# A change to a kernel

A Trainium2 kernel in raw Bass. Each change is traced through the code before it is run; then its result is given, and at the end why.

## The inputs

From the reference program:

~~~python
D_MODEL = 1024
BATCH = 1
SEQ = 512
DEPTH = 2
CHUNK = 64
N_MIXERS = 2
HEAD_DIM_GDN = 128
N_HEADS_GDN = D_MODEL // HEAD_DIM_GDN
GDN_DIM = N_HEADS_GDN * HEAD_DIM_GDN
CONV_K = 4
HEAD_DIM_FOX = 64
N_HEADS_FOX = D_MODEL // HEAD_DIM_FOX
FOX_DIM = N_HEADS_FOX * HEAD_DIM_FOX
Q_BLOCK = 128
N_GROUPS = 4
EXPERTS_PER_GROUP = 8
TOP_K = 2
D_EXPERT = D_MODEL // 4
EPS = 1e-6
kernel_name = 'hybrid_gdn_fox_hmoe_adaln'
_drawn_inputs = setup_inputs
def setup_inputs(seed: int = 0) -> dict:
    key = jax.random.key(seed)
    ks = jax.random.split(key, 24)
    nrm = lambda k, shape, s: jax.random.normal(k, shape, jnp.float32) * s
    n_a = (DEPTH + 1) // N_MIXERS
    n_b = DEPTH // N_MIXERS
    gdn_in = 4 * GDN_DIM + 2 * N_HEADS_GDN
    fox_in = 4 * FOX_DIM + N_HEADS_FOX
    dt = jnp.exp(jax.random.uniform(ks[7], (n_a, N_HEADS_GDN), jnp.float32,
                                    minval=math.log(1e-3), maxval=math.log(1e-1)))
    return {
        'x': nrm(ks[0], (BATCH, SEQ, D_MODEL), 1.0),
        'c': nrm(ks[1], (BATCH, D_MODEL), 1.0),
        'ada_w': nrm(ks[2], (DEPTH, D_MODEL, 6 * D_MODEL), 0.5 * D_MODEL ** -0.5),
        'ada_b': nrm(ks[3], (DEPTH, 6 * D_MODEL), 0.02),
        'gdn_w_in': nrm(ks[4], (n_a, D_MODEL, gdn_in), D_MODEL ** -0.5),
        'gdn_conv': nrm(ks[5], (n_a, CONV_K, 3 * GDN_DIM), CONV_K ** -0.5),
        'gdn_a_log': jnp.log(jax.random.uniform(ks[6], (n_a, N_HEADS_GDN), jnp.float32, minval=1.0, maxval=16.0)),
        'gdn_dt_bias': dt + jnp.log(-jnp.expm1(-dt)),
        'gdn_norm': 1.0 + nrm(ks[8], (n_a, HEAD_DIM_GDN), 0.02),
        'gdn_w_out': nrm(ks[9], (n_a, GDN_DIM, D_MODEL), GDN_DIM ** -0.5),
        'fox_w_in': nrm(ks[10], (n_b, D_MODEL, fox_in), D_MODEL ** -0.5),
        'fox_b_f': 3.0 + nrm(ks[11], (n_b, N_HEADS_FOX), 0.5),
        'fox_q_norm': 1.0 + nrm(ks[12], (n_b, HEAD_DIM_FOX), 0.02),
        'fox_k_norm': 1.0 + nrm(ks[13], (n_b, HEAD_DIM_FOX), 0.02),
        'fox_w_out': nrm(ks[14], (n_b, FOX_DIM, D_MODEL), FOX_DIM ** -0.5),
        'moe_w_group': nrm(ks[15], (DEPTH, D_MODEL, N_GROUPS), D_MODEL ** -0.5),
        'moe_b_group': nrm(ks[16], (DEPTH, N_GROUPS), 0.01),
        'moe_w_router': nrm(ks[17], (DEPTH, D_MODEL, N_GROUPS * EXPERTS_PER_GROUP), D_MODEL ** -0.5),
        'moe_b_router': nrm(ks[18], (DEPTH, N_GROUPS * EXPERTS_PER_GROUP), 0.01),
        'moe_w_gate_up': nrm(ks[19], (DEPTH, N_GROUPS, EXPERTS_PER_GROUP, D_MODEL, 2 * D_EXPERT), D_MODEL ** -0.5),
        'moe_w_down': nrm(ks[20], (DEPTH, N_GROUPS, EXPERTS_PER_GROUP, D_EXPERT, D_MODEL), D_EXPERT ** -0.5),
        'final_norm': 1.0 + nrm(ks[21], (D_MODEL,), 0.02),
    }
def setup_inputs(seed=0):
    import zlib
    import numpy as np
    out = dict(_drawn_inputs(seed))
    spreads = {}
    factors = {'gdn_norm': 6.449,
     'fox_b_f': 21.624,
     'fox_q_norm': 33.433,
     'fox_k_norm': 30.823,
     'moe_b_group': 30.096,
     'moe_b_router': 26.563,
     'final_norm': 7.515}
    for name, (base, spread) in spreads.items():
        noise = np.random.default_rng([zlib.crc32(name.encode()), seed]).standard_normal(out[name].shape)
        drawn = base * np.exp(spread * noise) if base else spread * noise
        out[name] = __import__('jax').numpy.asarray(drawn.astype(out[name].dtype))
    for name, factor in factors.items():
        out[name] = (out[name] * factor).astype(out[name].dtype)
    return out
~~~

## The kernel

This version passes the check below. Parts that the changes do not touch are left out, as marked.

~~~python
from contextlib import ExitStack
import numpy as np
import concourse.bass as bass
from concourse import mybir
F32 = mybir.dt.float32
F32R = mybir.dt.float32r
I32 = mybir.dt.int32
ALU = mybir.AluOpType
ACT = mybir.ActivationFunctionType
AX_X = mybir.AxisListType.X
P = 128
T, D = 512, 1024
NT, KD = T // P, D // P
# ... lines 14 to 23 left out
ADA_HEADS = 5
# ... lines 25 to 61 left out
def ds(i, n):
    return bass.ds(i, n)
class Link:
    def __init__(self, eng, sem, passed=None):
        self.eng, self.sem, self.base, self.k, self.passed = eng, sem, 0, 0, passed
# ... lines 67 to 83 left out
def build(nc, x, rows, ada_w, ada_b, gdn_w, gdn_ab, gdn_a_log, gdn_dt_bias, gdn_w_out,
          fox_w, fox_f, fox_b_f, fox_w_out, moe_rout_w, moe_rout_b, moe_w_gate_up, moe_w_down, final_norm, out):
    ctx = ExitStack()
    with ctx:
# ... lines 88 to 93 left out
        def sem(name):
            return ctx.enter_context(nc.semaphore(name))
# ... lines 96 to 123 left out
        before = sb("before", [P, P])
# ... lines 125 to 174 left out
        OT = cv(KD, T)
        after_ot = cv.at
        cv = Carve(after_ot)
        hrow = [cv(D) for _ in range(2)]
        sq_junk = cv(D)
        ymul = cv(512)
        def first_item(a):
            rows_of = lambda slot: Wr[:, slot].rearrange("p k n -> p (k n)")
            return (rows_of(1), rows_of(3), arena, Dr[:].rearrange("p s n -> p (s n)"))[a // 2][:, (a % 2) * 2048:(a % 2) * 2048 + 2048]
        cv = Carve(after_ot)
        cin = [cv(T + CONV - 1) for _ in range(2)]
        cv.at += 2
        qkv_at = cv.at
        qkv = [cv(T) for _ in range(3)]
        q_and_k = arena[:, qkv_at:qkv_at + 2 * T].rearrange("p (m t) -> p m t", m=2)
        sqq = cv(T)
        egB, dT = cv(T), cv(T)
        qg, qkT, aT, Xi = cv(T), cv(T), cv(T), cv(T)
        vb, kwn, kdec_k = cv(T), cv(T), cv(T)
        XiT, Pp = cv(T), cv(T)
        nt = [None] + [cv(T) for _ in range(LEVELS - 1)]
        vnew = cv(2, P)
        S = cv(P)
# ... lines 198 to 204 stand in the diff
        qkr = [cv(T) for _ in range(2)]
        sqr = [cv(T) for _ in range(2)]
        vT, eg, sgate, qh, kh = (cv(T) for _ in range(5))
        vS = cv(NT, P)
        cbS = cv(2, T)
        offs = [0, 128, 384, 768]
        cbT = [cv(1280) for _ in range(2)]
        sS = [cv(T) for _ in range(2)]
        pS = [cv(T) for _ in range(2)]
        pT = [cv(T) for _ in range(2)]
        cumn = cv(T)
        lf, tf1, tf2 = pS[0][:, 0:NT * 2 * H], sS[0][:, 0:NT * 2 * H], sS[1][:, 0:NT * 2 * H]
        mx, nmx, rsum = cv(8), cv(8), cv(8)
        rinv = cv(8)
        cv = Carve(7680)
        xg = [cv(D // 2) for _ in range(4)]
        xgT = [cv(4, P) for _ in range(2)]
        sg = [cv(P) for _ in range(2)]
        ac = [cv(P) for _ in range(2)]
        acT = [cv(P) for _ in range(2)]
        yo = [cv(512) for _ in range(2)]
        place = cv(2 * NT, P)
        tables_at = cv.at
# ... lines 228 to 242 left out
        both = cv((NT + 1) * NE)
# ... lines 244 to 278 left out
        PS = [ctx.enter_context(nc.psum_tensor(f"PS{i}", [P, 512], F32)) for i in range(8)]
# ... lines 280 to 290 left out
        ada_part, first_rows_ok = sem("ada_part"), sem("first_rows_ok")
        h_mod, ab_ps = sem("h_mod"), sem("ab_ps")
        ada_ps, ada_rowok = sem("ada_ps"), sem("ada_rowok")
        ada_out = sems("ada_out", 2)
        bc_in = sem("bc_in")
        gate_in = sem("gate_in")
        mix_w = sems("mix_w", 2)
        moe_w = sems("moe_w", 4) + [ada_in[0]]
        moe_w_from = (0, 0, 0, 0, 16 * 6 * ADA_HEADS)
        moe_d = sems("moe_d", 2) + [small_in, small2_in, ada_in[1]]
        moe_d_from = (0, 0, 16 * 4, 16 * 6, 16 * 4 * ADA_HEADS)
        n_rs, n_h, n_tr, n_ta, n_tb = sem("n_rs"), sem("n_h"), sem("n_tr"), sem("n_ta"), sem("n_tb")
        h_hi, h_lo = sem("h_hi"), sem("h_lo")
        w_hi, w_lo, w_lo_pool = sem("w_hi"), sem("w_lo"), sem("w_lo_pool")
        x_out = sem("x_out")
        proj_ps = sem("proj_ps")
        ev_pj = sem("ev_pj")
        conv_ok = sem("conv_ok")
        sq_ok = sem("sq_ok")
        decay_ps, decay_act, decay_dve = sem("decay_ps"), sem("decay_act"), sem("decay_dve")
        row_ok, gb_ps = sem("row_ok"), sem("gb_ps")
        rk_ok = sem("rk_ok")
        diff_ok, dT_ok, egb_ok = sem("diff_ok"), sem("dT_ok"), sem("egb_ok")
        qg_ok = sem("qg_ok")
# ... lines 315 to 321 stand in the diff
        fs_ps, fr_ok, qkh_ok = sem("fs_ps"), sem("fr_ok"), sem("qkh_ok")
        sqr_ok = sem("sqr_ok")
        vt_ps, vs_ok, sgt_ok = sem("vt_ps"), sem("vs_ok"), sem("sgt_ok")
        cum_out, cb_in, cbt_ok = sem("cum_out"), sem("cb_in"), sem("cbt_ok")
        sc_ps, sc_ok, pr_ok, pn_ok, pt_ps, pt_ok, pv_ps = (sem(n) for n in ("sc_ps", "sc_ok", "pr_ok", "pn_ok", "pt_ps", "pt_ok", "pv_ps"))
        on_ok = sem("on_ok")
        r_ps, r_e, r_both, r_rank, r_pos, idx_ok = (sem(n) for n in ("r_ps", "r_e", "r_both", "r_rank", "r_pos", "idx_ok"))
        hr_out = sems("hr_out", 2)
        y_in = ada_first
        slots_ps = sem("slots_ps")
        fin_ok = sem("fin_ok")
        M = {n: sem(f"moe_{n}") for n in ("xt_ps", "xt", "gu_ps", "sg", "ac", "at_ps", "at", "dn_ps", "yo", "cp_g", "cp_s")}
        M["xg"] = sems("moe_xg", 4)
        M["y"] = sems("moe_y", 2)
        M["done"] = sem("moe_done")
        more_free = sem("more_free")
        more_pe, more_dve, more_act = sem("more_pe"), sem("more_dve"), sem("more_act")
        more_cp = sems("more_cp", 2)
        more_xg = [sems(f"more_xg{i}_", 2) for i in range(2)]
        more_up, more_down, more_y = sems("more_up", 2), sems("more_down", 2), sems("more_y", 2)
        block = ctx.enter_context(nc.Block())
        t4 = lambda ap: ap.rearrange("p (n j) -> p n j", n=NT)
        over = lambda ap: ap.unsqueeze(2).to_broadcast([P, NT, P])
        @block.sync
        def _(sp):
# ... lines 347 to 353 left out
            def section_loads(w, h, slot, s):
                load(Wr[:, slot].rearrange("p k n -> p (k n)"), w[ds(h, 1)].rearrange("a p n -> p (a n)"), s)
# ... lines 356 to 373 left out
            def expert_load(i, e, slot):
                load(up_rows[slot], moe_w_gate_up[i, ds(e, 1)].rearrange("a p n -> p (a n)"), moe_w[slot])
            def down_load(i, e, slot):
                load(down_w[slot], moe_w_down[i, ds(e, 1)].rearrange("a p n -> p (a n)"), moe_d[slot])
            def ada_loads(d, parts):
                for r in parts:
# ... lines 380 to 385 left out
                    if r % 4 == 0:
                        if item < 4:
                            sp.wait_ge(first_rows_ok, 2)
                        else:
                            sp.wait_ge(ada_rowok, item - 3)
# ... lines 391 to 437 left out
            def experts(i):
# ... lines 439 to 485 left out
                def pair_of(j):
                    return [sp.value_load(item_i[0:1, ds(j * 2 + u, 1)], min_val=0, max_val=NE - 1) for u in range(2)]
                def up_more(e, u):
                    load(more_rows[u], moe_w_gate_up[i, ds(e, 1)].rearrange("a p n -> p (a n)"), more_up[u])
                def down_more(e, u):
                    load(Dr[:, u, :], moe_w_down[i, ds(e, 1)].rearrange("a p n -> p (a n)"), more_down[u])
# ... lines 492 to 530 left out
            def bias_rows(p):
                after(sp, cbt_ok, p * 2)
                load(cbS.rearrange("p a t -> p (a t)"),
                     cum_rows[ds(p * 2, 2), :].rearrange("a t -> (a t)").partition_broadcast(P), cb_in)
# ... lines 535 to 556 left out
        def _(pe):
            pairs = [0, 0]
            mm = nc.tensor.matmul
            tr = nc.tensor.transpose
            def tile(ap, n):
                return ap[:, n * P:n * P + P]
            def half_tile(ap, n):
                return ap[:, n * (P // 2):n * (P // 2) + P // 2]
            def busy(products):
                for _ in range(products):
                    mm(PS[7][:], ident[:], negmask[:, 0:4, :].rearrange("p l j -> p (l j)"), start=True, stop=True)
# ... lines 568 to 578 left out
            def narrow(phase, tiles, w, width):
                for n in tiles:
# ... lines 581 to 583 left out
                    for k in range(KD):
                        last = mm(PS[6][:, n * width:(n + 1) * width], tile(hT[:, k, :], n), w[:, k, :],
# ... lines 586 to 590 left out
            def quarters(bank, w, q):
                for kk in range(2):
                    for j in range(4):
                        last = mm(bank[32 * j:32 * j + 32, 0:ADA_W], cact[:, 2 * q + kk:2 * q + kk + 1].to_broadcast([P, 32]),
# ... lines 595 to 606 left out
            for i in range(2):
                for kk in range(2):
                    at = (2 * i + kk) * 4
                    last = mm(PS[1][:, at:at + 4], ada_acc[:, i, kk * P:kk * P + P], ident[:, 0:P:32], start=True, stop=True)
            last.then_inc(ada_ps, 1)
            for k in range(KD):
                pe.wait_ge(h_mod, k + 1)
                for n in range(NT):
                    last = mm(PS[6][:, n * 2 * H:(n + 1) * 2 * H], tile(hT[:, k, :], n), abW[:, k, :],
                              start=(k == 0 and n == 0), stop=(k == KD - 1 and n == NT - 1))
                last.then_inc(ab_ps, 1)
            def mm3(out_ap, a_hi, a_lo, b_hi, b_lo, k):
                mm(out_ap, a_hi, b_hi, start=(k == 0), stop=False)
                mm(out_ap, a_hi, b_lo, start=False, stop=False)
                return mm(out_ap, a_lo, b_hi, start=False, stop=(k == KD - 1))
# ... lines 622 to 640 left out
            mm(PS[5][:, 0:32], upto[:], la, start=True, stop=True)
            mm(PS[5][:, 32:64], ones[:], la, start=True, stop=True).then_inc(decay_ps, 1)
# ... lines 643 to 653 left out
            def front(d):
                pe.wait_ge(row_ok, d + 1)
                after(pe, ada_rowok, ada_stored(d))
                for n in range(NT):
                    last = mm(tile(PS[2], n), lah[:, n:n + 1].to_broadcast([P, P]), upto[:], start=True, stop=True)
                last.then_inc(gb_ps, 1)
                pe.wait_ge(sq_ok, d * 2 + 1)
                for n in range(NT):
                    last = tr(tile(PS[3], n), tile(qkv[1], n), ident[:])
                last.then_inc(k_ps, 1)
                for n in range(NT):
                    last = mm(PS[4 + n // 2][:, (n % 2) * 256:(n % 2) * 256 + 256].rearrange("p (m t) -> p m t", m=2),
                              tile(qkv[1], n), q_and_k[:, :, n * P:n * P + P], start=True, stop=True)
                    if n % 2 == 1:
                        last.then_inc(kq_ps, 1)
            def delta(d, fill, par, more=True):
                with_ada = not isinstance(d, int) or d < ADA_HEADS
                fill(0, 7)
                pe.wait_ge(xt_ok, d + 1)
                after(pe, ro_ok, d)
                for n in range(NT):
                    last = tr(tile(PS[6], n), tile(XiT, n), ident[:])
                last.then_inc(x1_ps, 1)
                fill(7, 9)
                for l in range(1, LEVELS):
# ... lines 679 to 685 left out
                    for n in range(NT):
                        cols_p = P if l < LEVELS - 1 else P // 2
                        last = mm(PS[4][:, n * P:n * P + cols_p], tile(nt[l], n), Xi[:, n * P:n * P + cols_p], start=True, stop=True)
                    last.then_inc(p_ps, 1)
                    fill(7 + 2 * l, 8 + 2 * l)
                    if with_ada:
                        ada_parts(d, (None, (0, 1), (2,), (3,), (4,), (5,), (6, 7))[l])
                    if l == 2:
                        pe.wait_ge(kd_ok, d + 1)
                        pe.wait_ge(sq_ok, d * 2 + 2)
                        for n in range(NT):
                            last = tr(tile(PS[3], n), tile(qkv[2], n), ident[:])
                        last.then_inc(v_ps, 1)
                    if l > 1:
                        pe.wait_ge(lv_ok, lv - 2)
                    pe.wait_ge(p_ok, d * 6 + l)
                    if l < LEVELS - 1:
                        for n in range(NT):
                            last = mm(packed(half_tile(PS[5], n), l), tile(XiT, n), half_of(tile(Pp, n), l, 0), start=True, stop=True)
                        last.then_inc(lv_ps, 1)
                    for n in range(NT):
                        if l < LEVELS - 1:
                            last = mm(packed(half_tile(PS[6], n), l), tile(Pp, n), half_of(tile(XiT, n), l, 1), start=True, stop=True)
                        else:
                            last = mm(half_tile(PS[6], n)[0:P // 2], Pp[:, n * P:n * P + P // 2], XiT[:, n * P + P // 2:n * P + P],
# ... lines 711 to 737 stand in the diff
                        last = mm(PS[6][:, 0:P], tile(kdec_k, n), vnew[:, n % 2, :], start=True, stop=True)
# ... lines 739 to 745 stand in the diff
                mm(PS[6][:], ones[:], osq, start=True, stop=True).then_inc(sso_ps, 1)
            def out_part(layer, w_sem, ready, fills):
                def fill(a, b):
                    for f in range(2 * (KD - 1) * a // fills, 2 * (KD - 1) * b // fills):
                        u, k = f // (KD - 1), f % (KD - 1)
                        if f == 0:
                            pe.wait_ge(ready, H - 2)
                            pe.wait_ge(w_sem[0], (layer + 1) * MIX_W)
                            out_banks_free(layer, 1)
                        if f == KD - 1:
                            out_banks_free(layer, 0)
                        if f == KD - 2:
                            pe.wait_ge(ready, H - 1)
                        mm(PS[u][:], tile(OT[:, k, :], u), Wr[:, 0, k, :], start=(k == 0), stop=False)
                return fill
            def out_banks_free(layer, less):
                pe.wait_ge(ev_pj if layer == 0 else fev, 4 * H - less)
            project(0, 0, KD, 4 * KD)
            front(0)
            def step(s, slot):
                delta(s - 1, lambda a, b: project(s, slot, a, b), 1 - slot)
            step(1, 1)
            for j in range(2):
# ... lines 769 to 773 left out
            def out_projection(layer, w_sem, ready, ready_n):
                pe.wait_ge(modq_in, 32 * (layer + 1))
                for k in range(KD):
                    last = mm(PS[3][:, 0:NG + NE], modq[:, layer, 0, k:k + 1].to_broadcast([P, P]), routW[:, layer, k, :],
# ... lines 778 to 781 left out
                for nh in range(2):
                    pe.wait_ge(w_sem[nh], (layer + 1) * MIX_W)
                    for n in range(NT):
# ... lines 785 to 787 left out
                        for k in range(KD - 1 if u < 2 else 0, KD):
                            last = mm(PS[u % 2][:], tile(OT[:, k, :], n), Wr[:, nh, k, :], start=(k == 0), stop=(k == KD - 1))
# ... lines 790 to 805 left out
            def experts(i):
# ... lines 807 to 810 left out
                mm(PS[4][:, 0:(NT + 1) * NE], before[:], both, start=True, stop=False)
                for a in range(NT):
                    last = mm(PS[4][:, (a + 1) * NE:(NT + 1) * NE], ones[:],
                              both[:, a * NE:(a + 1) * NE].unsqueeze(1).to_broadcast([P, NT - a, NE]), start=False, stop=(a == NT - 1))
                last.then_inc(r_rank, 1)
                def slot_products(part, c0, c1, cols_of):
                    pe.wait_ge(r_pos, 5 * i + (2 if part == 1 else 2 + part))
                    for u in range(2 * NT):
                        if part == 1 and u == NT:
                            pe.wait_ge(r_pos, 5 * i + 3)
                        last = mm(PS[5][:, 256 + c0:256 + c1], place[:, u, :], cols_of[:, u, 0:c1 - c0], start=(u == 0), stop=(u == 2 * NT - 1))
# ... lines 822 to 829 left out
                def gate_up_parts(out_bank, rows_t, w):
                    for k in range(KD):
                        at = rows_t[:, k % 4, C * (k // 4):C * (k // 4) + C]
                        for g in range(2):
                            last = mm(out_bank[C * g:C * g + C, 0:DE], at, w[:, k, g * DE:g * DE + DE], start=(k == 0), stop=(k == KD - 1))
                    return last
                def down_parts(out_bank, act_t, w):
                    for k in range(2):
                        for g in range(2):
                            last = mm(out_bank[C * g:C * g + C, :], act_t[:, C * k:C * k + C],
                                      w[:, k * D + g * 512:k * D + g * 512 + 512], start=(k == 0), stop=(k == 1))
                    return last
                def gate_up_two(out_bank, rows_t, ws):
                    for k in range(KD):
                        for g in range(2):
                            for b in range(2):
                                at = C * (k // 4) + 32 * b
                                last = mm(out_bank[C * g + 32 * b:C * g + 32 * b + 32, 0:DE], rows_t[:, k % 4, at:at + 32],
                                          ws[b][:, k, g * DE:g * DE + DE], start=(k == 0), stop=(k == KD - 1))
                    return last
                def down_two(out_bank, act_t, ws):
                    for k in range(2):
                        for g in range(2):
                            for b in range(2):
                                at = C * k + 32 * b
                                last = mm(out_bank[C * g + 32 * b:C * g + 32 * b + 32, :], act_t[:, at:at + 32],
# ... lines 856 to 942 left out
            def gate_sums():
                pe.wait_ge(decay_dve, 6)
                w16 = 2 * H
                for n in range(NT):
                    for a in range(n + 1):
                        last = mm(tile(PS[5], n)[0:w16, :], lf[:, a * w16:(a + 1) * w16], (upto if a == n else ones)[:],
# ... lines 949 to 963 left out
            def attend(p, fill):
                for m in range(2):
                    bank = PS[7 - 2 * m]
                    pe.wait_ge(sqr_ok, p * 2 + (m + 1))
                    mm(bank[:], halves_r[:], sqr_hi[:, m, :], start=True, stop=False)
                    mm(bank[:], halves_r[:], sqr_lo[:, m, :], start=False, stop=True).then_inc(fs_ps, 1)
                fill(0, 2)
# ... lines 971 to 974 left out
                fill(2, 7)
                def scores(qt):
# ... lines 977 to 981 left out
                    for a in range(2):
                        mm(PS[2 + a][:, 0:w], tile(qh, qt)[64 * a:64 * a + 64, :], kh[64 * a:64 * a + 64, 0:w],
                           start=True, stop=True).then_inc(sc_ps, 1)
                scores(0)
                for qt in range(NT):
                    fill(*((7, 10), (12, 16), (18, 21), (24, 28))[qt])
# ... lines 988 to 1001 left out
                    fill(*((10, 12), (16, 18), (21, 24), (28, 32))[qt])
# ... lines 1003 to 1005 left out
                    for n in range(qt + 1):
                        for a in range(2):
                            last = mm(tile(PS[6], qt)[64 * a:64 * a + 64, :], vS[:, n, 64 * a:64 * a + 64], tile(pT[a], n),
# ... lines 1009 to 1011 left out
            for k in range(KD + 2):
                if k < KD:
                    mm(PS[6][:, (NT - 1) * 2 * H:NT * 2 * H], tile(hT[:, k, :], NT - 1), fW[:, k, :],
# ... lines 1015 to 1031 left out
        def _(act):
# ... lines 1033 to 1036 left out
            def cp(dst, src):
                return nc.scalar.copy(dst, src)
# ... lines 1039 to 1044 left out
            def weights_hi(slot, pieces):
                for k in pieces:
                    cp(Whi[:, slot * KD + k, :], Wr[:, slot, k, :]).then_inc(w_hi, 1)
            def h_parts(phase):
# ... lines 1049 to 1053 left out
                for k in range(KD):
                    cp(hHi[:, k, :], hT[:, k, :]).then_inc(h_hi, 1)
# ... lines 1056 to 1071 left out
            def take_tile(phase, n):
# ... lines 1073 to 1079 left out
                cp(hT[:, 0:4, n * P:n * P + P], PS[2 + 2 * (n % 2)][:].rearrange("p (k j) -> p k j", k=4)).then_inc(n_ta, 1)
# ... lines 1081 to 1095 left out
            for k in range(KD):
                act.wait_ge(h_mod, k + 1)
                cp(hHi[:, k, :], hT[:, k, :]).then_inc(h_hi, 1)
# ... lines 1099 to 1103 left out
            link(A(t_ab2, t_ab2, ACT.Ln, bias=one_ap))
            A(beta, beta, ACT.Exp, scale=-1.0).then_inc(decay_act, 1)
            act.wait_ge(decay_dve, 3)
            link(A(nbeg, gc, ACT.Exp))
            link(A(kdecay, kdecay, ACT.Exp))
            A(egl, egl, ACT.Exp).then_inc(decay_act, 1)
            def take_product(s, m):
                act.wait_ge(proj_ps, s * 4 + (m + 1))
                if m == 2:
                    act.wait_ge(conv_ok, s * 3 + 1)
                else:
                    after(act, conv_ok, s * 3 + (-1 if m == 1 else 0))
                cp(cin[m % 2][:, CONV - 1:], PS[m % 2][:]).then_inc(ev_pj, 1)
            def delta(d, s, take, par, w_n=None):
                act.wait_ge(k_ps, d + 1)
                for n in range(NT):
                    ins = A(aT[:, n * P:n * P + P], PS[3][:, n * P:n * P + P], ACT.Square, accum_out=ssk[:, n:n + 1])
                link(ins)
                link(A(lnk, ssk, ACT.Ln, bias=eps_ap))
                A(rk, lnk, ACT.Exp, scale=-0.5)
                A(irk, lnk, ACT.Exp, scale=0.5).then_inc(rk_ok, 1)
                act.wait_ge(diff_ok, d + 1)
                A(dT, dT, ACT.Exp).then_inc(dT_ok, 1)
                A(egB, PS[2][:], ACT.Exp).then_inc(egb_ok, 1)
# ... lines 1128 to 1133 stand in the diff
                cp(Xi, PS[6][:]).then_inc(x1_ok, 1)
                for l in range(1, LEVELS):
                    act.wait_ge(p_ps, d * 6 + l)
                    if l < LEVELS - 1:
                        cp(Pp, PS[4][:]).then_inc(p_ok, 1)
                    else:
                        cp(half_of(Pp, l, 0), half_of(PS[4][:], l, 0)).then_inc(p_ok, 1)
                    if l == 4:
                        take(1)
                    if w_n is not None:
                        if l == 1:
                            act.wait_ge(mix_w[par], w_n * 16)
# ... lines 1146 to 1158 stand in the diff
                log_exp_tables()
            def head_norm(d):
                act.wait_ge(sso_ps, d + 1)
                link(A(rB, PS[6][:], ACT.Ln, bias=eps_c[:, 2:3], scale=1.0 / P))
                A(rB, rB, ACT.Exp, scale=-0.5).then_inc(ro_ok, 1)
            def take_gate(d, par):
                act.wait_ge(proj_ps, d * 4 + 4)
                cp(gate_s[par], PS[1][:]).then_inc(ev_pj, 1)
            def silus(s, gate, n):
                if n == 0 and s is not None:
                    act.wait_ge(conv_ok, s * 3 + 2)
                    A(qkv[1], qkv[1], ACT.Silu)
                if n == 1 and s is not None:
                    A(qkv[0], qkv[0], ACT.Silu).then_inc(sq_ok, 1)
                if n == 2 and gate is not None:
                    A(gate, gate, ACT.Silu)
                if n == 3 and s is not None:
                    act.wait_ge(conv_ok, s * 3 + 3)
                    A(qkv[2], qkv[2], ACT.Silu).then_inc(sq_ok, 1)
            def ada_item(d, i):
                if not isinstance(d, int) or d < ADA_HEADS:
                    act.wait_ge(ada_rowok, d * 2 + (i + 1))
                    act.dma_start(ada_rows[ds(d * 2 + (2 + i), 1)].rearrange("a j c -> (a j) c"), ada_acc[0:97:32, i, :]).then_inc(ada_out[i], 16)
            def step(s, slot, w_n=None):
# ... lines 1183 to 1199 left out
            def experts(i):
# ... lines 1201 to 1211 left out
                def act_turned(e, u):
# ... lines 1213 to 1215 left out
                    cp(acT[u], PS[4][:, 0:P]).then_inc(m["at"], 1)
# ... lines 1217 to 1238 left out
                with act.If(n_p > 0):
                    with act.Fori(0, n_p) as j:
# ... lines 1241 to 1244 left out
                        for u in range(2):
                            act.wait_ge(more_pe, jj * 8 + (13 + 2 * u))
                            cp(acT[u], PS[4][:, 0:P]).then_inc(more_act, 1)
# ... lines 1248 to 1257 left out
            def take_pair(p, m):
                act.wait_ge(fpj_ps, p * 4 + (m + 1))
                if m < 2:
# ... lines 1261 to 1264 left out
                    ins = cp(qkr[m], PS[m][:])
                elif m == 2:
                    after(act, vt_ps, p)
                    ins = cp(vT, PS[0][:])
# ... lines 1269 to 1272 left out
            def attend(p, take, par, w_n=None):
# ... lines 1274 to 1279 left out
                cp(vS.rearrange("p n c -> p (n c)"), PS[4][:]).then_inc(vs_ok, 1)
                if w_n is not None:
                    act.wait_ge(mix_w[par], MIX_W + w_n * 16)
                for qt in range(NT):
# ... lines 1284 to 1290 left out
                    if qt == 0:
                        take(0)
                    if w_n is not None:
                        weights_hi(par, (2 * qt,))
                    for a in range(2):
# ... lines 1296 to 1299 left out
                        cp(pT[a][:, 0:w], PS[4 + a][:, 0:w]).then_inc(pt_ok, 1)
                    if qt > 0:
                        take(qt)
# ... lines 1303 to 1323 left out
        def _(dve):
            pairs = [0, 0]
            TT, TS, STT = nc.vector.tensor_tensor, nc.vector.tensor_scalar, nc.vector.scalar_tensor_tensor
# ... lines 1327 to 1345 left out
            def h_tile(phase, n):
# ... lines 1347 to 1352 left out
                link(STT(out=hrow[n % 2], in0=X[:, n, :], scalar=rstd[:, n:n + 1], in1=scaleB, op0=ALU.mult, op1=ALU.mult))
# ... lines 1354 to 1397 left out
            link(STT(out=la, in0=t_ab, scalar=0.0, in1=t_ab2, op0=ALU.max, op1=ALU.add))
# ... lines 1399 to 1407 left out
            TS(nbeg, nbeg, -1.0, None, ALU.mult).then_inc(decay_dve, 1)
            dve.wait_ge(decay_dve, 4)
            def hcol(ap, d):
                return over(ap[:, ds(d * NT, NT)])
            def conv(s, m, taps_now=range(CONV)):
                src = cin[m % 2]
                for j in taps_now:
                    tap = taps[:, j * 3 + m:j * 3 + m + 1]
                    if j == 0:
                        dve.wait_ge(row_ok, s + 1)
                        dve.wait_ge(ev_pj, s * 4 + (m + 1))
                        link(TS(qkv[m], src[:, 0:T], tap, None, ALU.mult))
                    else:
                        ins = STT(out=qkv[m], in0=src[:, j:j + T], scalar=tap, in1=qkv[m], op0=ALU.mult, op1=ALU.add)
# ... lines 1422 to 1425 left out
            def exponents(d):
                dve.wait_ge(gb_ps, d + 1)
                for n in range(NT):
                    cs = slice(n * P, n * P + P)
                    ins = STT(out=dT[:, cs], in0=PS[2][:, cs], scalar=gc[:, ds(d * NT + n, 1)], in1=negtri[:],
                              op0=ALU.subtract, op1=ALU.add)
                ins.then_inc(diff_ok, 1)
            def ada_item(d, i):
                dve.wait_ge(ada_part, d * ADA_PER_HEAD + 4 * (i + 1))
                after(dve, ada_out[i], d * 16)
                TT(ada_acc[:, i, :], (PS[2], PS[7])[i][:, 0:ADA_W], ada_bias[:, i, :], ALU.add).then_inc(ada_rowok, 1)
            def head_out(d, par):
                dve.wait_ge(ro_ok, d + 1)
                link(STT(out=rB, in0=PS[7][:], scalar=cols[:, 104:105], in1=rB, op0=ALU.mult, op1=ALU.mult))
                TT(OT[:, ds(d, 1), :].rearrange("p a t -> p (a t)"), rB, gate_s[par], ALU.mult).then_inc(ot_ok, 1)
            def delta(d, s, par, split=True):
                product = lambda n, m: PS[4 + n // 2][:, (n % 2) * 256 + m * P:(n % 2) * 256 + m * P + P]
                dve.wait_ge(rk_ok, d + 1)
                TT(kdk, rk, kdecay[:, ds(d * NT, NT)], ALU.mult)
                link(TT(rb, rk, beta[:, ds(d * NT, NT)], ALU.mult))
                link(TT(bj, rb, rk, ALU.mult))
                dve.wait_ge(dT_ok, d + 1)
                dve.wait_ge(kq_ps, d * 2 + 2)
                for n in range(NT):
                    cs = slice(n * P, n * P + P)
                    ins = STT(out=aT[:, cs], in0=product(n, 1), scalar=bj[:, n:n + 1], in1=dT[:, cs], op0=ALU.mult, op1=ALU.mult)
                ins.then_inc(at_ok, 1)
                dve.wait_ge(at_ok, d + 1)
                link(TT(t4(XiT), t4(aT), negmask[:, 0:1, :].to_broadcast([P, NT, P]), ALU.mult))
                TT(t4(XiT), t4(XiT), ident[:].unsqueeze(1).to_broadcast([P, NT, P]), ALU.add).then_inc(xt_ok, 1)
                for n in range(NT):
                    cs = slice(n * P, n * P + P)
                    ins = STT(out=qkT[:, cs], in0=product(n, 0), scalar=rk[:, n:n + 1], in1=dT[:, cs], op0=ALU.mult, op1=ALU.mult)
# ... lines 1459 to 1465 stand in the diff
                for l in range(1, LEVELS):
                    lv = d * (2 * LEVELS - 3) + 2 * l
                    if l < LEVELS - 1:
                        dve.wait_ge(lv_ps, lv - 1)
                        TT(half_of(Xi, l, 0), half_of(Xi, l, 0), packed(PS[5][:, 0:T // 2], l), ALU.add).then_inc(lv_ok, 1)
                    dve.wait_ge(lv_ps, lv if l < LEVELS - 1 else lv - 1)
                    rows_p = slice(0, P if l < LEVELS - 1 else P // 2)
                    TT(half_of(XiT, l, 1)[rows_p], half_of(XiT, l, 1)[rows_p], packed(PS[6][:, 0:T // 2], l)[rows_p],
                       ALU.add).then_inc(lv_ok, 1)
                    if l in (3, 6) and (not isinstance(d, int) or d < ADA_HEADS):
                        ada_item(d, l // 3 - 1)
                    if l == 2:
                        dve.wait_ge(v_ps, d + 1)
                        TT(t4(vb), t4(PS[3][:]), over(irk), ALU.mult).then_inc(vb_ok, 1)
                    for k in PIECES[l] if split else ():
                        dve.wait_ge(w_hi, d * KD + (2 * KD + k + 1))
                        at = ds((d % 2) * KD + k, 1)
                        TT(Wlo[:, at, :], Wr[:, 0:2].rearrange("p s k n -> p (s k) n")[:, at, :], Whi[:, at, :],
                           ALU.subtract).then_inc(w_lo, 1)
                    if s is not None and l in (2, 3):
                        conv(s, 0, (2 * l - 4, 2 * l - 3))
                    if s is not None and l in (5, 6):
                        conv(s, 1, (2 * l - 10, 2 * l - 9))
                for n in range(NT - 1):
                    dve.wait_ge(s_ps, d * 3 + (n + 1))
                    if n == 0:
                        cpv(S, PS[6][:, 0:P]).then_inc(s_ok, 1)
                    else:
# ... lines 1494 to 1499 stand in the diff
                TT(osq, osq, sqq, ALU.add).then_inc(osum_ok, 1)
                if s is not None:
                    exponents(s)
            for m in range(3):
                conv(0, m)
            exponents(0)
            delta(0, 1, 0)
            for j in range(2):
                delta(j * 2 + 1, j * 2 + 2, 1)
                delta(j * 2 + 2, j * 2 + 3, 0)
            delta(H - 3, H - 2, 1)
            delta(H - 2, H - 1, 0, split=False)
            delta(H - 1, None, 1, split=False)
            head_out(H - 1, 1)
            def out_projection(layer):
                phase = 2 * layer + 1
                dve.wait_ge(modq_in, 32 * (layer + 1))
                link(TS(modq[:, layer, 1, :], modq[:, layer, 1, :], 1.0, None, ALU.add))
                dve.wait_ge(slots_ps, 4 * layer + 1)
                TT(routB[:, layer, :], routB[:, layer, :], PS[3][:, 0:NG + NE], ALU.add)
                for k in range(KD):
                    ins = TS(routW[:, layer, k, :], routW[:, layer, k, :], modq[:, layer, 1, k:k + 1], None, ALU.mult)
                ins.then_inc(r_pos, 1)
                dve.wait_ge(x_in, 16 * (layer + 2))
                dve.wait_ge(gate_in, 48 * layer + 16)
                for u in range(2 * NT):
                    nh, n = u // NT, u % NT
                    cs = slice(nh * 512, nh * 512 + 512)
# ... lines 1528 to 1530 left out
                    link(TT(ymul, PS[u % 2][:], gateB[:, cs], ALU.mult))
                    TT(X[:, n, cs], X[:, n, cs], ymul, ALU.add).then_inc(wo_ok, 1)
# ... lines 1533 to 1542 left out
            def route(i):
# ... lines 1544 to 1548 left out
                for n in range(NT):
                    ins = STT(out=lg[:, n, :], in0=PS[6][:, n * (NG + NE):(n + 1) * (NG + NE)], scalar=rstd[:, n:n + 1], in1=routB[:, i, :],
# ... lines 1551 to 1553 left out
                def first_max(src, w, mval, onehot, scratch):
                    link(red(mval, src, AX_X, ALU.max))
                    link(TT(scratch, src, b4(mval, w), ALU.is_equal))
                    link(STT(out=scratch, in0=scratch, scalar=-1000.0, in1=iot(w), op0=ALU.mult, op1=ALU.add))
# ... lines 1558 to 1566 left out
                link(STT(out=el8, in0=o1, scalar=4 * NEG, in1=el8, op0=ALU.mult, op1=ALU.add))
# ... lines 1568 to 1584 left out
                link(STT(out=key, in0=cnt, scalar=float(NE), in1=iota_e[:], op0=ALU.mult, op1=ALU.subtract))
# ... lines 1586 to 1607 left out
            def by_rows(i):
# ... lines 1609 to 1613 left out
                link(STT(out=order_s, in0=rank_e, scalar=own[:], in1=iota_e[:], op0=ALU.is_equal, op1=ALU.mult))
# ... lines 1615 to 1628 left out
            def blocks_of(slots, n):
# ... lines 1630 to 1632 left out
                link(STT(out=pos_m, in0=pos_b, scalar=-float(C), in1=slots, op0=ALU.mult, op1=ALU.add))
# ... lines 1634 to 1640 left out
            def item_rows():
# ... lines 1642 to 1646 left out
                link(STT(out=slot_p, in0=over_p, scalar=float(C * NI), in1=slot_p, op0=ALU.mult, op1=ALU.add))
                blocks_of(slot_p, NI + 1)
            def rows_over():
# ... lines 1650 to 1655 left out
                for b in range(1, NB):
                    link(STT(out=over_n, in0=over_r, scalar=b * C + 0.5, in1=over_n, op0=ALU.is_gt, op1=ALU.add))
            def more_places():
# ... lines 1659 to 1662 left out
                link(STT(out=more_at, in0=before_n, scalar=float(C), in1=cap, op0=ALU.mult, op1=ALU.subtract))
# ... lines 1664 to 1666 left out
                link(STT(out=slot_p, in0=over_p, scalar=float(NO_ROW), in1=slot_p, op0=ALU.mult, op1=ALU.add))
                link(TS(slot_p, slot_p, -float(NO_ROW), None, ALU.add))
            def more_items():
# ... lines 1670 to 1672 left out
                link(STT(out=item_s, in0=item_d, scalar=-0.5, in1=item_s, op0=ALU.is_gt, op1=ALU.mult))
# ... lines 1674 to 1683 left out
            def slot_table(part, c0, c1):
                cs = slice(c0, c1)
                made = PS[5][:, 256 + c0:256 + c1]
                dve.wait_ge(slots_ps, part)
                link(TS(slot_t[:, cs], made, 0.5, float(NO_ROW), ALU.is_lt, ALU.mult))
                link(STT(out=slot_f[:, cs], in0=made, scalar=half_m1[:], in1=slot_t[:, cs], op0=ALU.add, op1=ALU.add))
                cpv(slot_i[:, cs], slot_f[:, cs])
                link(TS(slot_t[:, cs], slot_f[:, cs], 2 * T - 0.5, float(-2 * T), ALU.is_ge, ALU.mult))
                TT(slot_g[:, cs], slot_f[:, cs], slot_t[:, cs], ALU.add).then_inc(idx_ok, 1)
# ... lines 1693 to 1772 left out
            def combine(i):
# ... lines 1774 to 1779 left out
                for n in range(NT):
                    dve.wait_ge(y_in[n], 32 * (i + 2))
                    link(STT(out=X[:, n, :], in0=Y[0][:, n, :], scalar=w1[:, n:n + 1], in1=X[:, n, :], op0=ALU.mult, op1=ALU.add))
                    STT(out=X[:, n, :], in0=Y[1][:, n, :], scalar=w2[:, n:n + 1], in1=X[:, n, :], op0=ALU.mult, op1=ALU.add).then_inc(wo_ok, 1)
# ... lines 1784 to 1786 left out
            def finish_tile(phase, n):
                if phase < 4:
                    take_tile(phase, n)
                else:
                    dve.wait_ge(n_rs, 4 * phase + n + 1)
                    STT(out=X[:, n, :], in0=X[:, n, :], scalar=rstd[:, n:n + 1], in1=shiftB, op0=ALU.mult, op1=ALU.mult).then_inc(fin_ok, 1)
# ... lines 1793 to 1802 left out
            STT(out=lf, in0=tf1, scalar=0.0, in1=tf2, op0=ALU.min, op1=ALU.subtract).then_inc(decay_dve, 1)
# ... lines 1804 to 1808 left out
            def attend(p, more=True):
                dve.wait_ge(fr_ok, p * 2 + 1)
                STT(out=qh, in0=qkr[0], scalar=cols[:, 105:106], in1=sqr[0], op0=ALU.mult, op1=ALU.mult).then_inc(qkh_ok, 1)
                dve.wait_ge(fr_ok, p * 2 + 2)
                STT(out=kh, in0=qkr[1], scalar=cols[:, 106:107], in1=sqr[1], op0=ALU.mult, op1=ALU.mult).then_inc(qkh_ok, 1)
# ... lines 1814 to 1838 left out
                TT(OT[:, ds(p, 1), :].rearrange("p a t -> p (a t)"), PS[6][:], sgate, ALU.mult).then_inc(on_ok, 1)
# ... lines 1840 to 1852 left out
        def _(pool):
# ... lines 1854 to 1862 left out
            sel(out=ident[:], in_=ident[:], pattern=[[-1, P]], compare_op=ALU.not_equal, fill=1.0, base=0, channel_multiplier=1)
            sel(out=upto[:], in_=ones[:], pattern=[[1, P]], compare_op=ALU.is_ge, fill=0.0, base=0, channel_multiplier=-1).then_inc(consts, 1)
            sel(out=before[:], in_=ones[:], pattern=[[1, P]], compare_op=ALU.is_ge, fill=0.0, base=-1, channel_multiplier=-1)
# ... lines 1866 to 1887 left out
            def weights_lo(slot, n, pieces=range(KD)):
                for k in pieces:
                    pool.wait_ge(w_hi, n + (k + 1))
                    at = ds(slot * KD + k, 1)
# ... lines 1892 to 1899 left out
            def head_rows(s):
# ... lines 1901 to 1904 left out
                g.tensor_copy(taps[:].unsqueeze(2), cols[:, 0:3 * CONV * KD].rearrange("p (c h) -> p c h", h=KD)[:, :, ds(s, 1)])
                g.tensor_copy(lah, la[:, ds(s * NT, NT)]).then_inc(row_ok, 1)
            def delta(d, s, par):
# ... lines 1908 to 1911 left out
                for l in range(1, LEVELS):
                    g.tensor_tensor(t4(nt[l]), t4(aT), negmask[:, l:l + 1, :].to_broadcast([P, NT, P]), ALU.mult).then_inc(nt_ok, 1)
# ... lines 1914 to 1921 left out
            def experts(i):
# ... lines 1923 to 1940 left out
                def take(e, u):
                    if isinstance(e, int):
                        gather(u, slot_g[:, e:e + 1], m["xg"][u])
                        return
                    g.tensor_copy(gidx_i[:, u, :], slot_g[:, ds(e, 1)]).then_inc(m["cp_g"], 1)
                    pool.wait_ge(m["cp_g"], e + (i * (NI - 8) - 7))
                    passed()
                    gather(u, gidx_i[:, u, :], m["xg"][u])
                def take_again(e, q):
                    pool.wait_ge(m["xt_ps"], e + (B + 1))
                    passed()
                    take(e + 4, q)
                def put(e, q, y_n):
# ... lines 1954 to 1957 left out
                    g.tensor_copy(sidx[:, u, :], slot_i[:, ds(e, 1)]).then_inc(m["cp_s"], 1)
# ... lines 1959 to 1962 left out
                for e in range(4):
                    take(e, e)
# ... lines 1965 to 1977 left out
                def gather_more(j, u):
                    g.tensor_copy(gidx_i[:, u, :], slot_g[:, ds(j * 2 + (u + NI), 1)]).then_inc(more_cp[i], 1)
                def scatter_more(j, u):
                    g.tensor_copy(sidx[:, 2 + u, :], slot_i[:, ds(j * 2 + (u + NI), 1)]).then_inc(more_cp[i], 1)
# ... lines 1982 to 2031 left out
            def attend(p, split=True):
# ... lines 2033 to 2035 left out
                for a in range(2):
                    for qt in range(NT):
                        w = (qt + 1) * P
                        last = g.affine_select(out=cbT[a][:, offs[qt]:offs[qt] + w], in_=cbS[:, a, 0:w], pattern=[[-1, w]],
                                               compare_op=ALU.is_ge, fill=NEG, base=qt * P, channel_multiplier=1)
# ... lines 2041 to 2098 left out
~~~

## The check

Each version is built for the chip and then run in the instruction-level simulator with its race detector on. The run must end, and the outputs must be finite and agree with the reference within bounds. A version can fail by a data race, a semaphore race, a deadlock, NaN or inf, wrong values, a read of memory that it has not written, or a refusal by the build. The simulator fills memory that was never written with NaN and refuses most reads of bytes that still belong to an earlier tile. The race detector takes semaphore waits and drains, with what follows from them, as order. Queue order serves between TensorE's matmuls and transposes, except in the row-tile case below; on another engine it does not order a compute instruction's write after an earlier compute instruction's read, whatever the distance. It also counts as data races, when nothing orders them, two engines on one PSUM bank and 32-partition quadrant, reads included; two matmuls from different row tiles of one tiling mode into one bank and quadrant; and two Pool instructions in which different Q7 cores both read or both write the same 16 partitions, the cores being counted from each operand's start partition. A wait on an engine's compute instruction covers its earlier compute instructions. Most reads of SBUF or PSUM bytes last written under another tensor's name are refused, padding included.

## Change 1, to the kernel above

~~~diff
--- before.py
+++ after.py
@@ -198,7 +198,7 @@
         la, gc, beta, nbeg, kdecay, egl, t_ab, t_ab2 = (cv(H * NT) for _ in range(8))
         lah = cv(NT)
         ssk, lnk, rk, irk, rb, bj, kdk = (cv(NT) for _ in range(7))
-        nWT = aT
+        kept_k = kwn
         gate_s = [shiftB[:, 0:T], shiftB[:, T:2 * T]]
         osq, rB = scaleB[:, 0:T], scaleB[:, T:2 * T]
         cv = Carve(after_ot)
@@ -315,7 +315,7 @@
         v_ps, k_ps, kq_ps = sem("v_ps"), sem("k_ps"), sem("kq_ps")
         vb_ok, kd_ok, at_ok, qkt_ok, xt_ok = sem("vb_ok"), sem("kd_ok"), sem("at_ok"), sem("qkt_ok"), sem("xt_ok")
         nt_ok, x1_ps, x1_ok, p_ps, p_ok, lv_ps, lv_ok = (sem(n) for n in ("nt_ok", "x1_ps", "x1_ok", "p_ps", "p_ok", "lv_ps", "lv_ok"))
-        wt_ps, wt_ok, vn_ps, vn_ok, s_ps, s_ok = (sem(n) for n in ("wt_ps", "wt_ok", "vn_ps", "vn_ok", "s_ps", "s_ok"))
+        ks_ps, u_ok, vn_ps, vn_ok, s_ps, s_ok = (sem(n) for n in ("ks_ps", "u_ok", "vn_ps", "vn_ok", "s_ps", "s_ok"))
         o_ps, osq_ok, osum_ok, sso_ps, ro_ok, ot_ok = (sem(n) for n in ("o_ps", "osq_ok", "osum_ok", "sso_ps", "ro_ok", "ot_ok"))
         wo_ps, wo_ok, modc_in = sem("wo_ps"), sem("wo_ok"), sem("modc_in")
         fpj_ps, fev = sem("fpj_ps"), sem("fev")
@@ -711,27 +711,25 @@
                                       start=True, stop=True)
                     last.then_inc(lv_ps, 1)
                     fill(8 + 2 * l, 9 + 2 * l)
-                fill(21, 24)
+                fill(21, 22)
                 pe.wait_ge(lv_ok, (d + 1) * (2 * LEVELS - 3))
-                for n in range(NT):
-                    last = mm(tile(PS[4], n), tile(kwn, n), tile(XiT, n), start=True, stop=True)
-                last.then_inc(wt_ps, 1)
+                f = 22
                 for n in range(NT):
                     if n == 0:
                         pe.wait_ge(vb_ok, d + 1)
-                    last = mm(PS[5][:, 0:P], tile(XiT, n), tile(vb, n), start=True, stop=(n == 0))
-                    if n > 0:
-                        if n == 1:
-                            pe.wait_ge(wt_ok, d + 1)
+                    else:
                         pe.wait_ge(s_ok, d * 3 + n)
-                        last = mm(PS[5][:, 0:P], tile(nWT, n), S, start=False, stop=True)
-                    last.then_inc(vn_ps, 1)
-                    fill(24 + 2 * n, 25 + 2 * n)
+                        mm(tile(PS[4], n), tile(kept_k, n), S, start=True, stop=True).then_inc(ks_ps, 1)
+                        mm(tile(PS[7], n), S, tile(qg, n), start=True, stop=False)
+                        fill(f, f + 1)
+                        f += 1
+                        pe.wait_ge(u_ok, d * 3 + n)
+                    mm(PS[5][:, 0:P], tile(XiT, n), tile(vb, n), start=True, stop=True).then_inc(vn_ps, 1)
+                    fill(f, f + 1)
+                    f += 1
                     if n == 0:
                         after(pe, ot_ok, d)
                         pe.wait_ge(qg_ok, d + 1)
-                    else:
-                        mm(tile(PS[7], n), S, tile(qg, n), start=True, stop=False)
                     pe.wait_ge(vn_ok, d * 4 + (n + 1))
                     last = mm(tile(PS[7], n), vnew[:, n % 2, :], tile(qkT, n), start=(n == 0), stop=True)
                     if n < NT - 1:
@@ -739,7 +737,9 @@
                         last.then_inc(s_ps, 1)
                     else:
                         last.then_inc(o_ps, 1)
-                    fill(25 + 2 * n, 26 + 2 * n)
+                    if n < NT - 1:
+                        fill(f, f + 1)
+                        f += 1
                 if more:
                     front(d + 1)
                 pe.wait_ge(osum_ok, d + 1)
@@ -1128,6 +1128,7 @@
                 if not isinstance(d, int) or d > 0:
                     head_norm(d - 1)
                 A(sqq, qkv[0], ACT.Square, scale=0.128)
+                cp(kept_k, qkv[1])
                 take_gate(d, par)
                 take(0)
                 act.wait_ge(x1_ps, d + 1)
@@ -1146,13 +1147,12 @@
                         weights_hi(par, PIECES[l])
                     if l == 4:
                         ada_item(d, 0)
-                act.wait_ge(wt_ps, d + 1)
-                cp(nWT, PS[4][:]).then_inc(wt_ok, 1)
-                take(2)
-                ada_item(d, 1)
                 for n in range(NT):
                     act.wait_ge(vn_ps, d * 4 + (n + 1))
                     nc.scalar.mul(vnew[:, n % 2, :], PS[5][:, 0:P], rb[:, n:n + 1]).then_inc(vn_ok, 1)
+                    if n == 0:
+                        take(2)
+                        ada_item(d, 1)
                     silus(s, gate_s[par], n)
                 act.wait_ge(o_ps, d + 1)
                 A(osq, PS[7][:], ACT.Square).then_inc(osq_ok, 1)
@@ -1459,7 +1459,6 @@
                 ins.then_inc(qkt_ok, 1)
                 dve.wait_ge(egb_ok, d + 1)
                 TT(qg, qkv[0], egB, ALU.mult).then_inc(qg_ok, 1)
-                TT(t4(kwn), t4(PS[3][:]), hcol(nbeg, d), ALU.mult)
                 TT(t4(kdec_k), t4(PS[3][:]), over(kdk), ALU.mult).then_inc(kd_ok, 1)
                 if not isinstance(d, int) or d > 0:
                     head_out(d - 1, 1 - par)
@@ -1494,6 +1493,10 @@
                         dve.wait_ge(s_ok, d * 3 + n)
                         STT(out=S, in0=S, scalar=egl[:, ds(d * NT + n, 1)], in1=PS[6][:, 0:P],
                             op0=ALU.mult, op1=ALU.add).then_inc(s_ok, 1)
+                    cs = slice((n + 1) * P, (n + 2) * P)
+                    dve.wait_ge(ks_ps, d * 3 + (n + 1))
+                    STT(out=vb[:, cs], in0=PS[4][:, cs], scalar=nbeg[:, ds(d * NT + (n + 1), 1)], in1=vb[:, cs],
+                        op0=ALU.mult, op1=ALU.add).then_inc(u_ok, 1)
                     if s is not None:
                         conv(s, 2, ((0, 1), (2,), (3,))[n])
                 dve.wait_ge(osq_ok, d + 1)
~~~

### Trace

**Step 1. Hunks.**
- H1: `nWT = aT` goes, and `kept_k = kwn` names existing arena bytes.
- H2: `wt_ps, wt_ok` become `ks_ps, u_ok`.
- H3: in the PE delta, the `kwn` x `XiT` product goes. For n>0 there is K·S into `tile(PS[4], n)`, an earlier `S` x `qg` into PS[7], a wait on `u_ok`, and one product into PS[5]. Fills are renumbered through `f`.
- H4: the last fill is conditional.
- H5: ACT gains `cp(kept_k, qkv[1])`.
- H6: ACT loses the `wt_ps` wait and the `nWT` copy. `take(2)` and `ada_item(d, 1)` move behind the n=0 `vn_ok`.
- H7: DVE loses the `kwn` product.
- H8: DVE gains an STT into `vb`, reading PS[4], with a `ks_ps` wait and a `u_ok` increment.

**Step 2. Is the algebra the same?** Before, PS[5] held XiTᵀ·vb + (kwnᵀ·XiT)ᵀ·S, which is XiTᵀ·(vb + kwn·S). Row t of `kwn` was key row t times `nbeg`. Now `mm(tile(PS[4], n), tile(kept_k, n), S)` gives K·S with tokens on partitions. The STT forms `PS[4]*nbeg + vb` with column d*NT+n+1 for tile n+1, and PS[5] is XiTᵀ times that. For n=0, S is zero in both versions. The values agree.

**Step 3. `kept_k`: written before it is read, and free when written?** ACT copies all T columns. `qkv[1]` of head d was finished by ACT's Silu. PE waits on `sq_ok` d*2+1 before `k_ps`, and ACT waits on `k_ps` d+1 at the head of `delta`, so the copy follows the Silu through semaphores. PE reads `kept_k` after `pe.wait_ge(p_ok, d * 6 + l)`, whose increment stands later on ACT than the copy. DVE's next `conv(s, 1)` overwrites `qkv[1]` at l=5 after waiting on `ev_pj` s*4+2; that comes from `take(1)` at l=4 on ACT, behind the copy. For reuse at d+1, ACT has waited on `o_ps` d+1, which stands behind the last `kept_k` matmul. These edges hold.

**Step 4. PS[4].** The Pp products were read by ACT, and PE waited on `p_ok` d*6+6. Trip n=1: PE writes columns 128:256 and increments `ks_ps` to d*3+1. DVE waits for that, reads, and raises `u_ok` to d*3+1, and PE waits for d*3+1. Trips n=2 and n=3 use d*3+2 and d*3+3. PE therefore never writes PS[4] while DVE reads it, and `front(d+1)` comes after the third `u_ok`. The STT takes only one tensor input from PSUM; its scalar is an SBUF pointer and its other input is SBUF, so the operands are legal for VectorE.

**Step 5. `vb` in place.** DVE wrote `vb` at l=2 and raised `vb_ok`. PE waits on it before n=0, hence before `ks_ps`, and DVE waits on `ks_ps`; its read of its own write is ordered that way. PE at n=0 reads columns 0:128, while the first STT writes 128:256. The next head's `vb` write waits on `v_ps`, which is behind all PE reads.

**Step 6. `S`.** PE n=1 reads S after `s_ok` d*3+1. DVE overwrites S for the next trip after `s_ps` d*3+2, which PE increments later in the same trip. This closes.

**Step 7. Fill count and deadlock.** f starts at 22. n=0 fills 22 and 23; n=1 fills 24, 25, 26; n=2 fills 27, 28, 29; n=3 fills 30 and 31. That is 32 in all. Product m=2 now ends with fill(23, 24), behind PE's wait on `vn_ok` d*4+1. ACT's `take(2)` needs `proj_ps` s*4+3, so it must stand behind the n=0 `vn_ok`, and it does. DVE reaches `conv(s, 2)` after `u_ok` and waits on `ev_pj` from that `take(2)`. No cycle appears.

**Step 8. What did the moved and removed ACT lines carry?** Before, ACT ran `take(2)`, then `ada_item(d, 1)` with `act.wait_ge(ada_rowok, d * 2 + (i + 1))`, and only then the first `vnew` product and `vn_ok`. PE's `pe.wait_ge(vn_ok, d * 4 + (n + 1))` therefore implied that DVE's second ada item had completed. That item reads `(PS[2], PS[7])[i][:, 0:ADA_W]`, which for i=1 is PS[7]. PE's next instruction, `mm(tile(PS[7], n), vnew..., start=(n == 0), stop=True)` at n=0, writes PS[7] columns 0:128. Does another edge still order them?

Take d=0. At l=6 DVE does the `XiT` add, raising `lv_ok` to 11, and only afterwards `ada_item(0, 1)`, the TT that reads PS[7] and raises `ada_rowok` to 2. PE's steps from there are:
- `lv_ok >= 11`: met by the add in front of the ada TT, so it does not cover the TT.
- `vb_ok >= 1`: from l=2, earlier.
- `after(pe, ot_ok, d)`: from `head_out`, earlier in the delta.
- `qg_ok >= 1`: before the level loop.
- `vn_ok >= 1`: from ACT, which now waits only on `vn_ps` 1 since its level loop. That loop's last ada wait is `ada_item(d, 0)`, needing `ada_rowok` 1, which is the PS[2] item.

None of these implies `ada_rowok` 2.

**Step 9. Could a fill supply the edge?** `project` lies in omitted lines. Fills 21 and 22 stand between the last `lv_ok` and the PS[7] write, and both belong to m=2, begun at 16. The `w_lo` split printed behind `ada_item` at l=6 serves section d+2 (`d * KD + (2 * KD + k + 1)`), whereas these fills project s=d+1. Nothing printed gives the needed edge. `ada_rowok` is next awaited by PE in `front(d+1)`, too late.

**Step 10. Is the conflict a real one?** The Trainium skill's page on PSUM states that TensorE writing and VectorE reading one bank and quadrant at once is a collision, even in disjoint columns. Here the columns also overlap: the matmul with start set may overwrite the ada sums before DVE has taken them. The ada quarters fill four groups of 32 partitions and the delta matmul writes all 128, so every quadrant is shared. It recurs at each head with ada work, d=0 to 4.

**Step 11. Remaining places.** PS[5] is rewritten at n only after `vn_ok` d*4+n, so ACT's read is over. `S` x `qg` into PS[7] now opens earlier at n>0, and the intervening matmuls go to PS[5] and the fill banks, so its written bits survive. By n=1, `s_ok` from DVE stands behind the ada TT, so only n=0 is exposed. `aT` is no longer reused as `nWT`, which removes accesses and adds none.

**Step 12. Weighing.** The algebra, counts and new handshakes hold. One fault remains: moving `ada_item(d, 1)` behind the first `vn_ok` drops the only printed edge from DVE's PS[7] read to PE's n=0 write. The missing order does not depend on timing, so the race detector is expected to report PS[7] at the first head. Wrong ada values would only be a later consequence.

Verdict before the run: it fails with a data race (chance of passing: 8 in 100).

### Result

The version failed with a data race.

~~~text
PsumBankConflict: PSUM bank conflict (core 0): PE WRITE(PS7) and the earlier DVE READ(PS7) both use PSUM bank 7, partitions 0-31, and nothing orders them: the earlier instruction is DVE instruction #122 and engine PE is only synchronized with DVE instructions through #121.
Prior Instruction I-11224 : DVE TensorTensor wait:S[ada_part]>=8 out=[dt.float32@ada_acc_set+256:[[512, 128], [1, 256]]] in=[dt.float32@PS7_set:[[512, 128], [1, 256]], dt.float32@ada_bias_set+256:[[512, 128], [1, 256]]] op=AluOpType.add  update:S[ada_rowok]++1
Current Instruction I-3003 :  PE Matmult wait:S[vn_ok]>=1 out=[dt.float32@PS7_set:[[512, 128], [1, 128]]] in=[dt.float32@arena_set+8712:[[16896, 128], [1, 128]], dt.float32@arena_set+15880:[[16896, 128], [1, 128]]] start_tensor_calc=True stop_tensor_calc=True tile_size=(128, 128) tile_position=(0, 0) 
~~~

## Trying a fix

Step 8 found it: DVE instruction #122 is the first head's second ada item, PE I-3003 the n=0 product, and `vn_ok>=1` reaches only #121. PE must wait for that item's `ada_rowok`; waiting there leaves ACT's new order intact.

~~~diff
--- before.py
+++ after.py
@@ -731,4 +731,6 @@
                         after(pe, ot_ok, d)
                         pe.wait_ge(qg_ok, d + 1)
+                        if with_ada:
+                            pe.wait_ge(ada_rowok, d * 2 + 2)
                     pe.wait_ge(vn_ok, d * 4 + (n + 1))
                     last = mm(tile(PS[7], n), vnew[:, n % 2, :], tile(qkT, n), start=(n == 0), stop=True)
~~~

Count d*2+2 is the one ACT's second ada item awaits, so the PS[7] read precedes every n=0 write. DVE raises it at l=6, from quarters PE has already issued, and before any wait on `s_ps`; no cycle follows. The next head's increments need later PE work, so the wait is not raced. `with_ada` spares heads without ada work. What remains is a second fault hidden in left-out lines, such as `project`. Chance of passing: 88 in 100.

The patched version passed the check.

The run confirms that the wait on `ada_rowok` closes the PS[7] race, and the check finds no further fault behind it; the patched version was not run on a chip. The patch cures the fault: DVE's read itself raises the awaited count. Only the overlap of the n=0 product with that read goes, and ACT keeps its new order. No other printed place needs the same mend.

## Why change 1 failed

The deciding rule, in the message and on the Trainium skill's page about PSUM, is that two engines on one bank and quadrant need an order. Before the change, ACT's wait for the second ada item, ahead of the first `vn_ok`, supplied it. On a chip an overlap raises `PSUM_COLLISION` and spoils data, and the start matmul can also overwrite ada sums still unread.

The trace in hindsight. Step 8 decided it, by asking what the moved ACT wait had carried; step 10 named the bank rule that the message reports.

Step 9 is false in "Fills 21 and 22 stand between the last `lv_ok` and the PS[7] write": `fill(21, 22)` is issued before `pe.wait_ge(lv_ok, ...)`, so only fill 22 stands between. Step 8, taking d=0, says of `ot_ok` "from `head_out`, earlier in the delta": `delta` calls no `head_out` at d=0, the call being guarded by `d > 0`. Neither alters the finding.

Step 9 rested on the left-out body of `project`. The result settles that doubt: nothing in it supplied the edge. The other handshakes, `ks_ps`, `u_ok` and `kept_k`, stand unchanged in the patched version, which passed.

To carry over. When a wait-carrying call on one engine is moved behind a semaphore increment, list every wait that the increment used to imply for its waiters through that call, and look for another edge before each access by those waiters, in PSUM or SBUF, that such a wait had ordered.
